# A change to a kernel

A Trainium2 kernel in raw Bass. Each change is traced through the code before it is run; then its result is given, and at the end why.

## The inputs

From the reference program:

~~~python
D_MODEL = 2048
BATCH = 1
SEQ = 256
DEPTH = 2
N_MIXERS = 2
N_A_LAYERS = (DEPTH + 1) // 2
N_B_LAYERS = DEPTH // 2
SWA_HEADS = 32
SWA_KV_HEADS = 4
SWA_HEAD_DIM = D_MODEL // SWA_HEADS
SWA_GROUP = SWA_HEADS // SWA_KV_HEADS
SWA_WINDOW = 128
SWA_BLOCK = SWA_WINDOW
SWA_QKV_COLS = (SWA_HEADS + 2 * SWA_KV_HEADS) * SWA_HEAD_DIM
DIFF_HEADS = 16
DIFF_HEAD_DIM = D_MODEL // (2 * DIFF_HEADS)
DIFF_V_DIM = 2 * DIFF_HEAD_DIM
Q_BLOCK = 128
MEM_LEN = 256
X_HEADS = 4
X_HEAD_DIM = 128
X_WIDTH = X_HEADS * X_HEAD_DIM
D_FF = 5632
CONV_WIDTH = 3
RMS_EPS = 1e-6
NEG_INF = -1e30
kernel_name = "hybrid_swa_sink_diffattn_memxattn_convffn"
_drawn_inputs = setup_inputs
def setup_inputs(seed: int = 0) -> dict:
    key = jax.random.key(seed)
    ks = iter(jax.random.split(key, 32))
    f32 = jnp.float32
    def normal(shape, scale):
        return jax.random.normal(next(ks), shape, f32) * scale
    def gain(shape):
        return 1.0 + normal(shape, 0.02)
    out_scale = (2.0 * DEPTH) ** -0.5
    return {
        "x": normal((BATCH, SEQ, D_MODEL), 1.0),
        "mem": normal((BATCH, MEM_LEN, D_MODEL), 1.0),
        "norm_mix": gain((DEPTH, D_MODEL)),
        "norm_cross": gain((DEPTH, D_MODEL)),
        "norm_mem": gain((DEPTH, D_MODEL)),
        "norm_ffn": gain((DEPTH, D_MODEL)),
        "norm_final": gain((D_MODEL,)),
        "swa_w_qkv": normal((N_A_LAYERS, D_MODEL, SWA_QKV_COLS), D_MODEL ** -0.5),
        "swa_w_o": normal((N_A_LAYERS, SWA_HEADS * SWA_HEAD_DIM, D_MODEL), (SWA_HEADS * SWA_HEAD_DIM) ** -0.5 * out_scale),
        "swa_sinks": normal((N_A_LAYERS, SWA_HEADS), 0.5),
        "diff_w_qkv": normal((N_B_LAYERS, D_MODEL, 3 * D_MODEL), D_MODEL ** -0.5),
        "diff_w_o": normal((N_B_LAYERS, DIFF_HEADS * DIFF_V_DIM, D_MODEL), (DIFF_HEADS * DIFF_V_DIM) ** -0.5 * out_scale),
        "diff_lambda_q1": normal((N_B_LAYERS, DIFF_HEAD_DIM), 0.1),
        "diff_lambda_k1": normal((N_B_LAYERS, DIFF_HEAD_DIM), 0.1),
        "diff_lambda_q2": normal((N_B_LAYERS, DIFF_HEAD_DIM), 0.1),
        "diff_lambda_k2": normal((N_B_LAYERS, DIFF_HEAD_DIM), 0.1),
        "diff_subln": gain((N_B_LAYERS, DIFF_V_DIM)),
        "x_w_q": normal((DEPTH, D_MODEL, X_WIDTH), D_MODEL ** -0.5),
        "x_w_kv": normal((DEPTH, D_MODEL, 2 * X_WIDTH), D_MODEL ** -0.5),
        "x_w_o": normal((DEPTH, X_WIDTH, D_MODEL), X_WIDTH ** -0.5 * out_scale),
        "ffn_w_up": normal((DEPTH, D_MODEL, 2 * D_FF), D_MODEL ** -0.5),
        "ffn_conv_w": normal((DEPTH, CONV_WIDTH, 2 * D_FF), CONV_WIDTH ** -0.5),
        "ffn_conv_b": normal((DEPTH, 2 * D_FF), 0.02),
        "ffn_w_down": normal((DEPTH, D_FF, D_MODEL), D_FF ** -0.5 * out_scale),
    }
def setup_inputs(seed=0):
    import zlib
    import numpy as np
    out = dict(_drawn_inputs(seed))
    spreads = {}
    factors = {'norm_mix': 4.917,
     'norm_cross': 8.0,
     'norm_mem': 8.0,
     'norm_ffn': 4.617,
     'norm_final': 2.787,
     'swa_sinks': 3.119,
     'diff_lambda_q2': 8.0,
     'diff_subln': 8.0,
     'ffn_conv_b': 4.715}
    for name, (base, spread) in spreads.items():
        noise = np.random.default_rng([zlib.crc32(name.encode()), seed]).standard_normal(out[name].shape)
        drawn = base * np.exp(spread * noise) if base else spread * noise
        out[name] = __import__('jax').numpy.asarray(drawn.astype(out[name].dtype))
    for name, factor in factors.items():
        out[name] = (out[name] * factor).astype(out[name].dtype)
    return out
~~~

## The kernel

This version passes the check below. Parts that the changes do not touch are left out, as marked.

~~~python
import math
from contextlib import ExitStack
import concourse.bass as bass
from concourse import mybir
F32 = mybir.dt.float32
F32R = mybir.dt.float32r
ALU = mybir.AluOpType
ACT = mybir.ActivationFunctionType
AX_X = mybir.AxisListType.X
P = 128
D_MODEL = 2048
SEQ = 256
# ... lines 13 to 17 left out
SWA_HEADS, SWA_KV, SWA_DIM, SWA_WINDOW = 32, 4, 64, 128
SWA_GROUP = SWA_HEADS // SWA_KV
DIFF_HEADS, DIFF_DIM = 16, 64
DIFF_GROUP = 4
# ... lines 22 to 24 left out
FF_CH = D_FF // P
FF_STEPS = FF_CH // 4
EPS = 1e-6
LAMBDA_INIT = 0.8 - 0.6 * math.exp(-0.3 * 1)
# ... lines 29 to 34 stand in the diff
B_FF = [B_X[0] + 2, None]
B_DIFF = B_FF[0] + 3 * FF_STEPS
B_X[1] = B_DIFF + 12 + 4
B_FF[1] = B_X[1] + 2
# ... lines 39 to 43 left out
def trunk(nc, x, mem, norm_mix, norm_cross, norm_mem, norm_ffn, norm_final,
# ... lines 45 to 48 left out
    with ExitStack() as ctx:
        def sb(name, shape, dt=F32):
            return ctx.enter_context(nc.sbuf_tensor(name, shape, dt))
# ... lines 52 to 58 left out
        xhi, xlo = xx[:, :, 0], xx[:, :, 1]
        work = sb("work", [P, 4, 4, SEQ])
        oo = sb("oo", [P, 4, 2, SEQ], F32R)
        ohi, olo = oo[:, :, 0], oo[:, :, 1]
        ckv = sb("ckv", [P, DEPTH, 2, 4 * SEQ])
        pbuf = sb("pbuf", [P, 2, 768])
        ptbuf = sb("ptbuf", [P, 2, 512])
        rstd = sb("rstd", [P, 2, SEQ])
        rcol = sb("rcol", [P, 2, TB])
        ident = sb("ident", [P, P])
        ones = sb("ones", [P, P])
        dist_swa = sb("dist_swa", [P, 3 * P])
        dist_diff = sb("dist_diff", [P, 3 * P])
# ... lines 72 to 80 stand in the diff
        warm = sb("warm", [P, R_FINAL + 1, 2])
        nlam = sb("nlam", [P, 1])
        stat = sb("stat", [P, 2, 5, 4])
        memT = work[:].rearrange("p a c t -> p (a c) t")
# ... lines 85 to 92 stand in the diff
        u_sb, yg_sb, yu_sb = work[:, 0], work[:, 1], work[:, 2]
        ck = [ckv[:, l, 0].rearrange("p (c t) -> p c t", c=4) for l in range(DEPTH)]
        cv = [ckv[:, l, 1].rearrange("p (b n) -> p b n", b=2) for l in range(DEPTH)]
        cross_p = work[:, 1:3].rearrange("p a c t -> p (a c t)").rearrange("p (j n) -> p j n", j=X_HEADS)
# ... lines 97 to 103 left out
        pair = [ctx.enter_context(nc.psum_tensor(f"pair{i}", [P, 1024], F32)) for i in range(4)]
        PA, PB, PC, PD = pair
        GATE_BANKS = [p[:, 512 * i:512 * i + 512] for p in (PA, PB) for i in range(2)]
        UP_BANKS = [p[:, 512 * i:512 * i + 512] for p in (PC, PD) for i in range(2)]
        pt_ps, pv_ps = PD[:, 0:512], PD[:, 512:768]
# ... lines 109 to 120 left out
        units_used = sem("units_used")
# ... lines 122 to 139 left out
        mem_kv = sem("mem_kv")
# ... lines 141 to 158 left out
        swa = Sems("swa", MIXER)
# ... lines 160 to 166 left out
        def hi_unit(act, b4, j):
            if isinstance(b4, int) and 4 * b4 + j >= UNITS:
                return
            s = j % SLOTS
            act.wait_ge(raw_landed[s], b4 * 16 + 16 * (j // 4 + 1))
            if not (isinstance(b4, int) and 4 * b4 + j < SLOTS):
                act.wait_ge(units_used, b4 * 4 + j - SLOTS + 1)
            act.activation(whi[:, s], raw[:, s], ACT.Copy).then_inc(hi_ready, 1)
        def lo_unit(dve, b4, j):
            if isinstance(b4, int) and 4 * b4 + j >= UNITS:
                return
            s = j % SLOTS
            dve.wait_ge(hi_ready, b4 * 4 + j + 1)
            dve.tensor_tensor(wlo[:, s], raw[:, s], whi[:, s].bitcast(F32), ALU.subtract)\
               .then_inc(lo_ready, 1)
# ... lines 182 to 195 left out
        def square_quarter(act, r, src, cg):
            if cg >= 2 and r < 2:
                act.wait_ge(sq_added, 3 * r + cg - 1)
            part = src[:, 4 * cg:4 * cg + 4].rearrange("p c t -> p (c t)")
# ... lines 200 to 241 left out
        def proj_unit(pe, b4, j, dst, ahi, alo, kq, first, last, cols=4):
            s = j % SLOTS
            pe.wait_ge(lo_ready, b4 * 4 + j + 1)
            for m in range(cols):
                for k in range(4):
                    w = slice(m * P, (m + 1) * P)
                    ins = triple(pe, dst[:, m * SEQ:(m + 1) * SEQ], whi[:, s, k, w], wlo[:, s, k, w],
                                 ahi[:, 4 * kq + k], alo[:, 4 * kq + k],
                                 start=first and m % 2 == 0 and k == 0, stop=last and k == 3)
            return ins
        def wide_unit(pe, b4, j, banks, act2, kq, last, added=None, count=None):
# ... lines 253 to 272 left out
        def token_unit(pe, b4, j, dst, kq, first, last, c0=0, n=512):
# ... lines 274 to 282 left out
        def scaled_by_rstd(dve, dst, src, r, factor=1.0):
# ... lines 284 to 288 left out
        def add_to_h(dve, src, nb):
            part = h[:, 4 * nb:4 * nb + 4].rearrange("p c t -> p (c t)")
            return dve.tensor_tensor(part, part, src, ALU.add)
        def scale_out(eng, b, nb):
            eng.wait_ge(rcol_ready, 4 + b)
            eng.wait_ge(y_ready, 4 * b + nb + 1)
            part = y_tokens[nb][:, b]
# ... lines 296 to 302 left out
        def _(sp):
            def load(b4, j, src):
                if isinstance(b4, int) and 4 * b4 + j < SLOTS:
                    sp.wait_ge(turned, 4 if j < 2 else 8)
                else:
                    sp.wait_ge(lo_ready, b4 * 4 + j - SLOTS + 1)
                sp.dma_start(raw[:, j % SLOTS], src).then_inc(raw_landed[j % SLOTS], 16)
            def by_rows(w):
                return w.rearrange("(k p) n -> p k n", p=P)
            sp.dma_start(ident[:], const_ident).then_inc(ident_landed, 16)
# ... lines 313 to 315 left out
            for i, src in enumerate((mem[0, 0:P], mem[0, P:2 * P], x[0, 0:P], x[0, P:2 * P])):
                sp.dma_start(raw[:, i], src.rearrange("p (k n) -> p k n", k=4)).then_inc(tokens_landed[i], 16)
            for l in range(DEPTH):
                w = by_rows(x_w_kv[l])
                for nb in range(2):
                    for kq in range(KQ):
                        load(B_MEM + 2 * l + nb, kq, w[:, 4 * kq:4 * kq + 4, 512 * nb:512 * nb + 512])
            def column_block(b4, w, nb, j0=0, step=1):
                for kq in range(KQ):
                    load(b4, j0 + step * kq, w[:, 4 * kq:4 * kq + 4, 512 * nb:512 * nb + 512])
# ... lines 326 to 345 stand in the diff
                    load(B_X[l] + 1, nb, by_rows(x_w_o[l])[:, :, 512 * nb:512 * nb + 512])
                wu, wd = by_rows(ffn_w_up[l]), by_rows(ffn_w_down[l])
                column_block(B_FF[l], wu, 0)
                column_block(B_FF[l] + 1, wu, FF_STEPS)
                with sp.Fori(1, FF_STEPS) as i:
                    gcol = sp.snap(i * 512)
                    ucol = sp.snap(i * 512 + D_FF)
                    drow = sp.snap(i * 4 - 4)
# ... lines 354 to 363 left out
            wq, wo = by_rows(diff_w_qkv[0]), by_rows(diff_w_o[0])
# ... lines 365 to 367 left out
            with sp.Fori(1, 3) as g:
                qcol = sp.snap(g * 512 + 512)
                kcol = sp.snap(g * 512 + 512 + D_MODEL)
                vcol = sp.snap(g * 512 + 512 + 2 * D_MODEL)
                orow = sp.snap(g * 4 - 4)
                b4 = g * 4 + (B_DIFF + 2)
                for j in range(8):
                    i = j // 2
                    if j % 2 == 0:
                        src = wq[:, 4 * i:4 * i + 4, bass.ds(qcol, 512)]
                    else:
                        src = wo[:, bass.ds(orow, 4), 512 * i:512 * i + 512]
# ... lines 380 to 416 left out
        def _(pe):
# ... lines 418 to 437 left out
            def turn_tables():
              pe.wait_ge(consts_landed, 16 * 10)
              pe.wait_ge(x_copied, 4)
              for l in range(DEPTH):
                for w in range(4):
                    c0 = 256 + (4 * l + w) * P
                    n = 4 * l + w
                    dst = PC[:, n * 88:(n + 1) * 88] if n < 4 else PD[:, (n - 4) * 88:(n - 3) * 88]
# ... lines 446 to 449 left out
            for l in range(DEPTH):
# ... lines 451 to 461 left out
                if l == 1:
                    pe.wait_ge(mem_kv, 2)
                for kq in range(KQ):
                    ins = token_unit(pe, B_MEM + 2 * l + 1, kq, PB, kq, kq == 0, kq == 3)
                    ins.then_inc(units_used, 1)
                    if l == 0 and kq == 1:
                        turn_rstd(pe, R_MEM)
            Q0, Q1 = slice(0, P), slice(P, 2 * P)
            for kq in range(KQ):
                pe.wait_ge(x_lo, 4 * X_MIX[0] + kq + 1)
                if kq == 0:
                    pe.wait_ge(mem_kv, 3)
                proj_unit(pe, B_SWA, kq, PD, xhi, xlo, kq, kq == 0, kq == 3, cols=2)
                token_unit(pe, B_SWA, kq, PD[:, 512:1024], kq, kq == 0, kq == 3, c0=256, n=256)\
                    .then_inc(units_used, 1)
            pe.wait_ge(rcol_ready, 1)
            ssq_matmul(pe, R_MIX[0])
            for kq in range(KQ):
                ins = proj_unit(pe, B_SWA + 1, kq, PA, xhi, xlo, kq, kq == 0, kq == 3)
# ... lines 481 to 498 stand in the diff
                    pe.wait_ge(s["pT_evac"], g * per + j)
                for src_cols, dst_cols in blocks:
# ... lines 501 to 554 stand in the diff
                    pe.wait_ge(s["h_added"], 11 + nb)
                ins = proj_part(pe, b4, nb, pair[nb], last_ohi, last_olo, k)
                if k == 3:
                    ins.then_inc(units_used, 1)
            def last_blocks(s, b4):
                for nb, k in ((0, 2), (1, 2), (0, 3), (1, 3)):
                    last_part(s, b4, nb, k)
                for nb in (2, 3):
# ... lines 563 to 572 stand in the diff
            FOUR = [(slice(b * 256 + k * P, b * 256 + (k + 1) * P), slice(k * 256 + b * P, k * 256 + (b + 1) * P))
                    for b in range(2) for k in range(2)]
            def cross(l):
                s = crs[l]
                prev = (swa, dif)[l]
                def cross_scores(j):
                    pe.wait_ge(s["q_evac"], j // 2 + 1)
                    if j == 0:
                        pe.wait_ge(prev["h_added"], 16)
# ... lines 582 to 585 left out
                    ins.then_inc(s["scores"], 1)
                def cross_pv(j):
                    pe.wait_ge(s["pT_evac"], j + 1)
                    if j == 1:
                        pe.wait_ge(s["exped"], 1)
                    if j >= 2:
                        pe.wait_ge(s["o_lo"], j - 1)
# ... lines 593 to 759 left out
            def diff_scores(g, j):
# ... lines 761 to 767 left out
                for m in range(2):
                    half = slice(64 * m, 64 * m + 64)
                    dst = PC[:, 512 * m:512 * m + 384]
# ... lines 771 to 773 left out
            def diff_pv(g, j):
# ... lines 775 to 777 left out
                pT = ptbuf[:, j % 2]
# ... lines 779 to 862 left out
        def _(act):
# ... lines 864 to 879 left out
            for t in range(16):
# ... lines 881 to 884 left out
                if 5 <= t < 9:
                    act.wait_ge(units_used, t)
# ... lines 887 to 894 left out
                if t >= 13:
                    act.wait_ge(units_used, t)
                    x_hi_quarter(act, h, G_MIX[0], t - 13)
            act.wait_ge(units_used, 16)
            x_hi_quarter(act, h, G_MIX[0], 3)
            for t in range(8):
                hi_unit(act, B_SWA, t + AHEAD)
                if t == 4:
                    root(act, R_MIX[0])
            def evac_probs(s, g, per, j, n):
                act.wait_ge(s["pT"], g * per + j + 1)
# ... lines 906 to 925 stand in the diff
                    act.wait_ge(s["h_added"], g * 4)
                act.activation(ohi[:], o_sb, ACT.Copy).then_inc(s["o_hi"], 1)
            def o_hi_half(s, i):
                if s is swa:
                    act.wait_ge(s["o_evac"], 12 + 2 * i + 2)
                else:
# ... lines 932 to 964 stand in the diff
                    act.wait_ge(s["h_added"], added + nb + 1)
                    x_hi_quarter(act, h, col, nb)
                    square_quarter(act, r, h, nb)
                act.activation(warm[:, r, 0:1], ones[:, 0:1], ACT.Sqrt)
            final_blocks(swa, B_SWA + 8, X_CROSS[0], R_CROSS[0], G_CROSS[0], 12)
            def cross(l):
                s = crs[l]
                def exp(j):
                    act.wait_ge(s["negmax"], j + 1)
                    for b in range(TB):
                        cols, i = slice(b * 256, b * 256 + 256), 2 * (j // 2) + b
                        ins = act.activation(cross_p[:, j, cols], cross_s[j][:, cols], ACT.Exp,
                                             bias=stat[:, j % 2, 1, i:i + 1],
                                             accum_out=stat[:, j % 2, 2, i:i + 1])
                    ins.then_inc(s["exped"], 1)
                def o_hi(j):
                    act.wait_ge(s["pv"], j + 1)
                    act.activation(ohi[:, j], cross_o[j % 2], ACT.Copy).then_inc(s["o_hi"], 1)
# ... lines 983 to 1000 left out
            def final_rows():
                hi_unit(act, B_FF[1] + 3 * FF_STEPS - 1, AHEAD)
                act.activation(warm[:, R_FINAL, 0:1], ones[:, 0:1], ACT.Sqrt)
                for b in range(TB):
                    for nb in range(4):
                        act.wait_ge(part_added, 4 * b + nb + 1)
                        act.activation(squared[b][:, 512 * nb:512 * nb + 512], h_tokens[nb][:, b], ACT.Square,
                                       accum_out=stat[:, b, 2, nb:nb + 1]).then_inc(part_squared, 1)
# ... lines 1009 to 1012 left out
            def mlp(l):
                s = ffn[l]
                def low_part(n, done, p):
# ... lines 1016 to 1018 left out
                    for i in range(2):
                        src = p[i][:].rearrange("p (m a t) -> p m a t", m=2, a=2)[:, :, 1]
# ... lines 1021 to 1092 left out
            def diff_exp(g, j):
                a = j % 2
                act.wait_ge(dif["negmax"], g * 4 + j + 1)
                for m in range(2):
                    for b, cols in enumerate((slice(384 * m, 384 * m + P), slice(384 * m + P, 384 * m + 3 * P))):
                        i = 2 * m + b
                        ins = act.activation(pbuf[:, a, cols], pbuf[:, a, cols], ACT.Exp,
                                             bias=stat[:, a, 1, i:i + 1], accum_out=stat[:, a, 2, i:i + 1])
# ... lines 1101 to 1154 left out
            def half_root(i):
                act.wait_ge(dif["o_var"], GROUPS + i)
                part = q_flat[:, 512 * i:512 * i + 512]
# ... lines 1158 to 1177 left out
        def _(dve):
# ... lines 1179 to 1239 left out
            for t in range(8):
                lo_unit(dve, B_SWA, t + AHEAD)
                if t == 4:
# ... lines 1243 to 1245 left out
                    for kv in range(SWA_KV):
                        src = slice(64 * (kv % 2), 64 * (kv % 2) + 64)
# ... lines 1248 to 1250 left out
                if t == 7:
                    copy_rcol(dve, R_MIX[0])
                    dve.wait_ge(rcol_ready, 2)
                    for b in range(TB):
                        ins = dve.tensor_scalar(swa_v[:, b], PD[:, 512 + b * 256:512 + (b + 1) * 256],
                                                rcol[:, 1, b:b + 1], None, ALU.mult)
                    ins.then_inc(swa["k_evac"], 1)
            def evac_q(s, g, done, factor):
                dve.wait_ge(units_used, done)
                scaled_by_rstd(dve, q_sb, PA[:], 1, factor).then_inc(s["q_evac"], 1)
            def swa_queries(i, done):
# ... lines 1262 to 1301 stand in the diff
            def o_lo_half(s, i):
                part = slice(2 * i, 2 * i + 2)
                dve.wait_ge(s["o_hi"], GROUPS + i)
                dve.tensor_tensor(last_olo[:, part], o_sb[:, part], last_ohi[:, part].bitcast(F32),
                                  ALU.subtract).then_inc(s["o_lo"], 1)
# ... lines 1307 to 1355 stand in the diff
                    part = h[:, 4 * nb + 2 * i:4 * nb + 2 * i + 2]
                    ins = dve.tensor_tensor(part, part, p[i][:].rearrange("p (m a t) -> p m a t", m=2, a=2)[:, :, 0],
                                            ALU.add)
                ins.then_inc(s["h_half"], 1)
                dve.wait_ge(s["h_half"], count)
                for i in range(2):
                    part = h[:, 4 * nb + 2 * i:4 * nb + 2 * i + 2]
                    ins = dve.tensor_tensor(part, part, p[i][:].rearrange("p (m a t) -> p m a t", m=2, a=2)[:, :, 1],
                                            ALU.add)
                ins.then_inc(s["h_added"], 1)
# ... lines 1366 to 1381 left out
            def cross(l):
# ... lines 1383 to 1390 left out
                def maxima(j):
                    cols = slice(2 * (j // 2), 2 * (j // 2) + 2)
# ... lines 1393 to 1399 left out
                def normalize(j):
# ... lines 1401 to 1405 left out
                    for b in range(TB):
                        part = cross_p[:, j, b * 256:(b + 1) * 256]
                        ins = dve.tensor_scalar(part, part, stat[:, j % 2, 4, c0 + b:c0 + b + 1], None, ALU.mult)
                    ins.then_inc(s["p_ready"], 1)
                def o_lo(j):
# ... lines 1411 to 1435 left out
            def final_rows():
                dve.wait_ge(final_gain_landed, 16)
                for b in range(TB):
                    for nb in range(4):
                        part = h_tokens[nb][:, b]
# ... lines 1441 to 1462 left out
            def mlp(l):
                s = ffn[l]
                def evac_u(n, side, chunk, p):
# ... lines 1466 to 1469 left out
                    for i in range(2):
                        high = p[i][:].rearrange("p (m a t) -> p m a t", m=2, a=2)[:, :, 0]
                        part = u_sb[:, 2 * i:2 * i + 2]
# ... lines 1473 to 1555 left out
            def evac_v(g, done):
                dve.wait_ge(units_used, done)
# ... lines 1558 to 1572 left out
            def diff_bias_max(g, j):
                a = j % 2
                n = g * 4 + j
                dve.wait_ge(dif["scores"], n + 1)
                if not isinstance(g, int) or 4 * g + j >= 2:
                    dve.wait_ge(dif["pT"], n - 1)
                if j == 0 and (not isinstance(g, int) or g >= 1):
# ... lines 1580 to 1586 stand in the diff
                for m in range(2):
                    dve.tensor_reduce(stat[:, a, 0, 2 * m:2 * m + 1], pbuf[:, a, 384 * m:384 * m + P], AX_X, ALU.max)
                    ins = dve.tensor_reduce(stat[:, a, 0, 2 * m + 1:2 * m + 2],
                                            pbuf[:, a, 384 * m + P:384 * m + 3 * P], AX_X, ALU.max)
                ins.then_inc(dif["maxed"], 1)
                dve.wait_ge(dif["maxed"], n + 1)
                dve.tensor_scalar(stat[:, a, 1, :], stat[:, a, 0, :], -1.0, None, ALU.mult)\
                   .then_inc(dif["negmax"], 1)
            def diff_combine(g, j):
                a = j % 2
                n = g * 4 + j
                dve.wait_ge(dif["exped"], n + 1)
                dve.reciprocal(stat[:, a, 4, :], stat[:, a, 2, :]).then_inc(dif["recips"], 1)
                dve.wait_ge(dif["recips"], n + 1)
                dve.tensor_scalar(stat[:, a, 3, 0:2], stat[:, a, 4, 2:4], nlam[:], None, ALU.mult)\
                   .then_inc(dif["summed"], 1)
                dve.wait_ge(dif["summed"], n + 1)
# ... lines 1604 to 1613 left out
                ins.then_inc(dif["p_ready"], 1)
            def diff_norm_first(g):
                dve.wait_ge(dif["o_ssq"], g + 1)
                dve.wait_ge(dif["pv"], g * 4 + 4)
                dve.tensor_scalar(ssum, PC[:], 1.0 / P, EPS, ALU.mult, ALU.add).then_inc(dif["o_var"], 1)
            def diff_norm_last(g):
                dve.wait_ge(dif["o_root"], g + 1)
                dve.reciprocal(ssum, ssum).then_inc(dif["o_rstd"], 1)
                dve.wait_ge(dif["o_rstd"], g + 1)
                flat = o_sb.rearrange("p c t -> p (c t)")
                dve.scalar_tensor_tensor(out=flat, in0=flat, scalar=subln[:], in1=ssum, op0=ALU.mult,
                                         op1=ALU.mult).then_inc(dif["o_normed"], 1)
# ... lines 1626 to 1632 stand in the diff
                    lo_unit(dve, b4, j0 + t + AHEAD)
                    if t == (4 if behind else 3):
                        diff_norm_first(g)
                        diff_norm_last(g)
                    if t == 4:
                        evac_k(g + 1, b4 * 4 + j0 + 4)
                    if t == 5:
                        o_lo_all(dif, g)
# ... lines 1641 to 1661 left out
            def half_norm_last(i):
                part = q_flat[:, 512 * i:512 * i + 512]
# ... lines 1664 to 1692 left out
        "x_w_q", "x_w_kv", "x_w_o", "ffn_w_up", "ffn_conv_w", "ffn_conv_b", "ffn_w_down"]
def shape_constants():
    import numpy as np
    row = np.arange(P)[:, None]
# ... lines 1697 to 1703 stand in the diff
        "const_dist_swa": near.astype(np.float32),
        "const_dist_diff": far.astype(np.float32),
        "const_slopes": np.tile(np.array(slopes, np.float32), (P, 1)),
    }
# ... lines 1708 to 1722 left out
~~~

## The check

Each version is built for the chip and then run in the instruction-level simulator with its race detector on. The run must end, and the outputs must be finite and agree with the reference within bounds. A version can fail by a data race, a semaphore race, a deadlock, NaN or inf, wrong values, a read of memory that it has not written, or a refusal by the build. The simulator fills memory that was never written with NaN and refuses most reads of bytes that still belong to an earlier tile.

## Change 1, to the kernel above

~~~diff
--- before.py
+++ after.py
@@ -29,6 +29,14 @@
 MASKED = -1e34
 SLOTS = 4
 AHEAD = 3
+SWA_PAIRS = SWA_HEADS // 2
+GROUP_PAIRS = SWA_GROUP // 2
+Q_UNITS, O_UNITS = 4 * (SWA_KV - 1), 4 * SWA_KV
+O_LAG = GROUP_PAIRS + 1
+def q_index(n):
+    return n + max(0, n - 1 - O_LAG)
+def o_index(m):
+    return m + min(m + O_LAG + 2, Q_UNITS)
 B_MEM = 0
 B_SWA = B_MEM + 2 * DEPTH
 B_X = [B_SWA + 5 + 4, None]
@@ -72,9 +80,9 @@
         gains = sb("gains", [P, P])
         conv = sb("conv", [P, DEPTH, 4, 2 * FF_CH])
         cs = sb("cs", [P, 2, 4, 4])
-        slopes = sb("slopes", [P, 12])
+        slopes = sb("slopes", [P, SWA_HEADS + DIFF_GROUP])
         sinks = sb("sinks", [P, SWA_HEADS])
-        sinkg = sb("sinkg", [P, SWA_GROUP])
+        neg_sinks = sb("neg_sinks", [P, SWA_HEADS])
         subln = sb("subln", [P, 1])
         lamv = sb("lamv", [P, 4, DIFF_DIM])
         lams = sb("lams", [P, 4])
@@ -85,8 +93,7 @@
         q_sb, k_sb, v_sb, o_sb = (work[:, i] for i in range(4))
         v_flat = work[:, 2].rearrange("p c t -> p (c t)")
         swa_v = v_flat[:, 0:512].rearrange("p (b n) -> p b n", b=2)
-        swa_kg = v_flat[:, 512:768]
-        swa_vg = v_flat[:, 768:896].rearrange("p (b n) -> p b n", b=2)
+        pair_probs = [pbuf[:, i].rearrange("p (i n) -> p i n", i=2) for i in range(2)]
         diff_v = v_flat.rearrange("p (b n) -> p b n", b=2)
         last_ohi, last_olo = xhi[:, CH - 4:CH], xlo[:, CH - 4:CH]
         q_flat, k_flat = (work[:, i].rearrange("p c t -> p (c t)") for i in range(2))
@@ -326,20 +333,17 @@
             wq, wo = by_rows(swa_w_qkv[0]), by_rows(swa_w_o[0])
             column_block(B_SWA, wq, 4)
             column_block(B_SWA + 1, wq, 0)
-            column_block(B_SWA + 2, wq, 1)
-            with sp.Fori(1, 3) as g:
-                qcol = sp.snap(g * 512 + 512)
-                orow = sp.snap(g * 4 - 4)
-                for j in range(8):
-                    i = j // 2
-                    if j % 2 == 0:
-                        src = wq[:, 4 * i:4 * i + 4, bass.ds(qcol, 512)]
-                    else:
-                        src = wo[:, bass.ds(orow, 4), 512 * i:512 * i + 512]
-                    load(g * 2 + (B_SWA + 1), j, src)
-            for g in (2, 3):
-                for nb in range(4):
-                    load(B_SWA + 5 + g, nb, wo[:, 4 * g:4 * g + 4, 512 * nb:512 * nb + 512])
+            for n in range(5):
+                g, kq = 1 + n // 4, n % 4
+                load(B_SWA + 2, q_index(n), wq[:, 4 * kq:4 * kq + 4, 512 * g:512 * g + 512])
+            for p in range(4, SWA_PAIRS + 1 + 4):
+                n, m = p + 1, p - O_LAG
+                if n < Q_UNITS:
+                    g, kq = 1 + n // 4, n % 4
+                    load(B_SWA + 2, q_index(n), wq[:, 4 * kq:4 * kq + 4, 512 * g:512 * g + 512])
+                if 0 <= m < O_UNITS:
+                    g, nb = m // 4, m % 4
+                    load(B_SWA + 2, o_index(m), wo[:, 4 * g:4 * g + 4, 512 * nb:512 * nb + 512])
             def cross_and_ffn(l):
                 column_block(B_X[l], by_rows(x_w_q[l]), 0)
                 for nb in range(4):
@@ -481,18 +485,20 @@
                 ins.then_inc(units_used, 1)
                 if kq == 1:
                     turn_rstd(pe, R_MIX[0])
-            def swa_scores(g, j):
-                if j % 4 == 0:
-                    pe.wait_ge(swa["q_evac"], g * 2 + j // 4 + 1)
-                if j == 0:
-                    pe.wait_ge(swa["group_ready"], g + 1)
-                if not isinstance(g, int) or 8 * g + j >= 2:
-                    pe.wait_ge(swa["biased"], g * 8 + j - 1)
-                half = slice(64 * (j % 2), 64 * (j % 2) + 64)
-                dst = PC[:, 512 * (j % 2):512 * (j % 2) + 384]
-                pe.matmul(dst[:, 0:P], q_sb[half, j // 2, Q0], swa_kg[half, 0:P], start=True, stop=True)
-                pe.matmul(dst[:, P:3 * P], q_sb[half, j // 2, Q1], swa_kg[half, :], start=True, stop=True)\
-                  .then_inc(swa["scores"], 1)
+            def swa_scores(p):
+                g, c = p // GROUP_PAIRS, p % GROUP_PAIRS
+                if c % 2 == 0:
+                    pe.wait_ge(swa["q_evac"], 2 * g + c // 2 + 1)
+                if p >= 1:
+                    pe.wait_ge(swa["biased"], p)
+                halves = [slice(64 * i, 64 * i + 64) for i in range(2)]
+                for i, half in enumerate(halves):
+                    pe.matmul(PC[:, 512 * i:512 * i + P], q_sb[half, c, Q0], k_sb[half, g, 0:P],
+                              start=True, stop=True)
+                for i, half in enumerate(halves):
+                    ins = pe.matmul(PC[:, 512 * i + P:512 * i + 3 * P], q_sb[half, c, Q1], k_sb[half, g, :],
+                                    start=True, stop=True)
+                ins.then_inc(swa["scores"], 1)
             def turn_probs(s, g, per, j, src, blocks):
                 pe.wait_ge(s["p_ready"], g * per + j + 1)
                 if not isinstance(g, int) or per * g + j >= 1:
@@ -501,54 +507,72 @@
                     ins = pe.transpose(pt_ps[:, dst_cols], src[:, src_cols], ident[:])
                 ins.then_inc(s["pT"], 1)
             THREE = [(slice(i * P, (i + 1) * P),) * 2 for i in range(3)]
-            def swa_pv(g, j):
-                pe.wait_ge(swa["pT_evac"], g * 8 + j + 1)
-                if j % 2 == 0 and (not isinstance(g, int) or 8 * g + j >= 2):
-                    pe.wait_ge(swa["o_evac"], g * 4 + j // 2)
-                half = slice(64 * (j % 2), 64 * (j % 2) + 64)
-                pT = ptbuf[:, j % 2]
-                pe.matmul(pv_ps[half, 0:P], swa_vg[:, 0], pT[:, 0:P], start=True, stop=True)
-                pe.matmul(pv_ps[half, P:2 * P], swa_vg[:, 0], pT[:, P:2 * P], start=True, stop=False)
-                pe.matmul(pv_ps[half, P:2 * P], swa_vg[:, 1], pT[:, 2 * P:3 * P], start=False, stop=True)\
-                  .then_inc(swa["pv"], 1)
+            def swa_turn(p, i):
+                pe.wait_ge(swa["p_ready"], 2 * p + i + 1)
+                if 2 * p + i >= 1:
+                    pe.wait_ge(swa["pT_evac"], 2 * p + i)
+                for b in range(3):
+                    ins = pe.transpose(pt_ps[:, b * P:(b + 1) * P], pair_probs[p % 2][:, i, b * P:(b + 1) * P],
+                                       ident[:])
+                ins.then_inc(swa["pT"], 1)
+            def swa_pv(p):
+                g = p // GROUP_PAIRS
+                v = slice(g * SWA_DIM, (g + 1) * SWA_DIM)
+                pe.wait_ge(swa["pT_evac"], 2 * p + 2)
+                if p >= 1:
+                    pe.wait_ge(swa["o_evac"], p)
+                halves = [slice(64 * i, 64 * i + 64) for i in range(2)]
+                for i, half in enumerate(halves):
+                    pe.matmul(pv_ps[half, 0:P], swa_v[:, 0, v], ptbuf[:, i, 0:P], start=True, stop=True)
+                for i, half in enumerate(halves):
+                    pe.matmul(pv_ps[half, P:2 * P], swa_v[:, 0, v], ptbuf[:, i, P:2 * P], start=True, stop=False)
+                for i, half in enumerate(halves):
+                    ins = pe.matmul(pv_ps[half, P:2 * P], swa_v[:, 1, v], ptbuf[:, i, 2 * P:3 * P],
+                                    start=False, stop=True)
+                ins.then_inc(swa["pv"], 1)
+            def swa_q_unit(n):
+                if n % 4 == 0:
+                    pe.wait_ge(swa["q_evac"], 2 * (n // 4) + 2)
+                proj_unit(pe, B_SWA + 2, q_index(n), PA, xhi, xlo, n % 4, n % 4 == 0, n % 4 == 3)\
+                    .then_inc(units_used, 1)
+            def swa_o_unit(m):
+                if m == 0:
+                    pe.wait_ge(mem_kv, 4)
+                if m % 4 == 0:
+                    pe.wait_ge(swa["o_lo"], m // 4 + 1)
+                if m >= 1:
+                    pe.wait_ge(swa["h_added"], m)
+                proj_unit(pe, B_SWA + 2, o_index(m), PB, ohi, olo, 0, True, True).then_inc(units_used, 1)
             def o_unit(s, g, b4, j, nb, with_q):
                 if nb == 0:
                     pe.wait_ge(s["o_lo"], g)
-                    if s is swa:
-                        pe.wait_ge(mem_kv, 4)
-                    else:
-                        pe.wait_ge(s["k_evac"], g)
+                    pe.wait_ge(s["k_evac"], g)
                 elif with_q:
                     pe.wait_ge(s["h_added"], g * 4 - 4 + nb)
                 elif nb >= 2:
                     pe.wait_ge(s["h_added"], g * 4 - 5 + nb)
                 proj_unit(pe, b4, j, PB if with_q else pair[nb % 2], ohi, olo, 0, True, True)\
                     .then_inc(units_used, 1)
-            def swa_group(g, with_q, with_o):
-                b4 = g * 2 + (B_SWA + 1) if with_o else B_SWA + 2
-                if with_o and not with_q:
-                    b4 = B_SWA + 7
-                for j in range(8):
-                    swa_scores(g, j)
-                    if j % 2 == (0 if with_o else 1) and with_q:
-                        if j < 2:
-                            pe.wait_ge(swa["q_evac"], g * 2 + 2)
-                        proj_unit(pe, b4, j if with_o else j // 2, PA, xhi, xlo, j // 2, j < 2, j >= 6)\
-                            .then_inc(units_used, 1)
-                    if j % 2 == 1 and with_o:
-                        o_unit(swa, g, b4, j if with_q else j // 2, j // 2, with_q)
-                    if j >= 1:
-                        turn_probs(swa, g, 8, j - 1, pbuf[:, (j - 1) % 2], THREE)
-                    if j >= 2:
-                        swa_pv(g, j - 2)
-                if with_q:
-                    turn_probs(swa, g, 8, 7, pbuf[:, 1], THREE)
-                    swa_pv(g, 6)
-                    swa_pv(g, 7)
-            swa_group(0, True, False)
-            with pe.Fori(1, 3) as g:
-                swa_group(g, True, True)
-            swa_group(3, False, True)
+            pe.wait_ge(swa["k_evac"], 1)
+            swa_scores(0)
+            swa_q_unit(0)
+            for p in range(SWA_PAIRS + 1):
+                if p + 1 < SWA_PAIRS:
+                    swa_scores(p + 1)
+                if p >= 1:
+                    swa_turn(p - 1, 1)
+                if p + 1 < Q_UNITS:
+                    swa_q_unit(p + 1)
+                    if p >= 1:
+                        swa_pv(p - 1)
+                    swa_turn(p, 0)
+                    if p >= O_LAG:
+                        swa_o_unit(p - O_LAG)
+                else:
+                    swa_o_unit(p - O_LAG)
+                    swa_pv(p - 1)
+                    if p < SWA_PAIRS:
+                        swa_turn(p, 0)
             def last_part(s, b4, nb, k):
                 pe.wait_ge(s["o_lo"], GROUPS + k // 2)
                 if k == 0:
@@ -563,10 +587,7 @@
                     proj_unit(pe, b4, nb, pair[nb], last_ohi, last_olo, 0, True, True)\
                         .then_inc(units_used, 1)
             last_part(swa, B_SWA + 8, 0, 0)
-            turn_probs(swa, 3, 8, 7, pbuf[:, 1], THREE)
-            swa_pv(3, 6)
             last_part(swa, B_SWA + 8, 1, 0)
-            swa_pv(3, 7)
             last_part(swa, B_SWA + 8, 0, 1)
             last_part(swa, B_SWA + 8, 1, 1)
             last_blocks(swa, B_SWA + 8)
@@ -906,20 +927,29 @@
                 if not isinstance(g, int) or per * g + j >= 2:
                     act.wait_ge(s["pv"], g * per + j - 1)
                 act.activation(ptbuf[:, j % 2, 0:n], pt_ps[:, 0:n], ACT.Copy).then_inc(s["pT_evac"], 1)
-            def swa_exp(g, j):
-                a = j % 2
-                act.wait_ge(swa["negmax"], g * 8 + j + 1)
-                act.activation(pbuf[:, a, 0:P], pbuf[:, a, 0:P], ACT.Exp, bias=stat[:, a, 1, 0:1],
-                               accum_out=stat[:, a, 2, 0:1])
-                act.activation(pbuf[:, a, P:3 * P], pbuf[:, a, P:3 * P], ACT.Exp, bias=stat[:, a, 1, 1:2],
-                               accum_out=stat[:, a, 2, 1:2])
-                act.activation(stat[:, a, 3, 0:2], stat[:, a, 1, 0:2], ACT.Exp, bias=sinkg[:, j:j + 1])\
-                   .then_inc(swa["exped"], 1)
-            def swa_o_evac(g, c):
-                act.wait_ge(swa["pv"], g * 8 + 2 * c + 2)
-                if c == 0 and (not isinstance(g, int) or g >= 1):
-                    act.wait_ge(swa["o_lo"], g)
-                act.activation(o_sb[:, c], pv_ps, ACT.Copy).then_inc(swa["o_evac"], 1)
+            def swa_exp(p):
+                a = p % 2
+                act.wait_ge(swa["negmax"], p + 1)
+                for i in range(2):
+                    probs = pair_probs[a][:, i]
+                    act.activation(probs[:, 0:P], probs[:, 0:P], ACT.Exp, bias=stat[:, a, 1, 2 * i:2 * i + 1],
+                                   accum_out=stat[:, a, 2, 2 * i:2 * i + 1])
+                    act.activation(probs[:, P:3 * P], probs[:, P:3 * P], ACT.Exp,
+                                   bias=stat[:, a, 1, 2 * i + 1:2 * i + 2],
+                                   accum_out=stat[:, a, 2, 2 * i + 1:2 * i + 2])
+                    ins = act.activation(stat[:, a, 3, 2 * i:2 * i + 2], stat[:, a, 1, 2 * i:2 * i + 2], ACT.Exp,
+                                         bias=sinks[:, 2 * p + i:2 * p + i + 1])
+                ins.then_inc(swa["exped"], 1)
+            def swa_pT_evac(p, i):
+                act.wait_ge(swa["pT"], 2 * p + i + 1)
+                if p >= 1:
+                    act.wait_ge(swa["pv"], p)
+                act.activation(ptbuf[:, i, 0:3 * P], pt_ps[:, 0:3 * P], ACT.Copy).then_inc(swa["pT_evac"], 1)
+            def swa_o_evac(p):
+                act.wait_ge(swa["pv"], p + 1)
+                if p >= GROUP_PAIRS and p % GROUP_PAIRS == 0:
+                    act.wait_ge(swa["o_lo"], p // GROUP_PAIRS)
+                act.activation(o_sb[:, p % GROUP_PAIRS], pv_ps, ACT.Copy).then_inc(swa["o_evac"], 1)
             def o_hi_all(s, g, src_ready):
                 act.wait_ge(s[src_ready], g * 4 + 4 if src_ready == "o_evac" else g + 1)
                 if not isinstance(g, int) or g >= 1:
@@ -932,33 +962,27 @@
                     act.wait_ge(s["o_normed"], GROUPS + i)
                 act.activation(last_ohi[:, 2 * i:2 * i + 2], o_sb[:, 2 * i:2 * i + 2], ACT.Copy)\
                    .then_inc(s["o_hi"], 1)
-            def swa_group(g, with_q, with_o):
-                b4 = g * 2 + (B_SWA + 1) if with_o else B_SWA + 2
-                if with_o and not with_q:
-                    b4 = B_SWA + 7
-                for j in range(8):
-                    if with_q and with_o:
-                        hi_unit(act, b4, j + AHEAD)
-                    elif j % 2 == (0 if with_q else 1):
-                        hi_unit(act, b4, j // 2 + AHEAD)
-                    if j >= 4 and j % 2 == 0:
-                        swa_o_evac(g, (j - 4) // 2)
-                    swa_exp(g, j)
-                    if j == 7 and not with_q:
-                        o_hi_half(swa, 0)
-                    if j >= 1:
-                        evac_probs(swa, g, 8, j - 1, 3 * P)
-                swa_o_evac(g, 2)
-                evac_probs(swa, g, 8, 7, 3 * P)
-                swa_o_evac(g, 3)
-                if with_q:
-                    o_hi_all(swa, g, "o_evac")
-                else:
-                    o_hi_half(swa, 1)
-            swa_group(0, True, False)
-            with act.Fori(1, 3) as g:
-                swa_group(g, True, True)
-            swa_group(3, False, True)
+            swa_exp(0)
+            hi_unit(act, B_SWA + 2, q_index(0) + AHEAD)
+            for p in range(SWA_PAIRS + 1):
+                if p >= 1:
+                    swa_pT_evac(p - 1, 1)
+                if p + 1 < Q_UNITS:
+                    hi_unit(act, B_SWA + 2, q_index(p + 1) + AHEAD)
+                if p + 1 < SWA_PAIRS:
+                    swa_exp(p + 1)
+                if p + 1 >= Q_UNITS:
+                    hi_unit(act, B_SWA + 2, o_index(p - O_LAG) + AHEAD)
+                if p >= 1:
+                    swa_o_evac(p - 1)
+                if p < SWA_PAIRS:
+                    swa_pT_evac(p, 0)
+                if p in (4, 8, 12):
+                    o_hi_all(swa, p // 4 - 1, "o_evac")
+                if p in (14, 16):
+                    o_hi_half(swa, p // 2 - 7)
+                if p >= O_LAG and p + 1 < Q_UNITS:
+                    hi_unit(act, B_SWA + 2, o_index(p - O_LAG) + AHEAD)
             def final_blocks(s, b4, n, r, col, added):
                 for nb in range(4):
                     hi_unit(act, b4, nb + AHEAD)
@@ -1262,40 +1286,38 @@
                 dve.wait_ge(units_used, done)
                 scaled_by_rstd(dve, q_sb[:, 2 * i:2 * i + 2], PA[:, 512 * i:512 * i + 512], 1,
                                SWA_DIM ** -0.5).then_inc(swa["q_evac"], 1)
-            def swa_prepare(g):
-                dve.tensor_copy(swa_kg.rearrange("p (a t) -> p a t", a=1), k_sb[:, bass.ds(g, 1)])
-                dve.tensor_copy(swa_vg, swa_v[:, :, bass.ds(g * SWA_DIM, SWA_DIM)])
-                if not (isinstance(g, int) and g == 0):
-                    dve.tensor_scalar(slopes[:, 0:8], slopes[:, 0:8], 0.25, None, ALU.mult)
-                dve.tensor_copy(sinkg[:], sinks[:, bass.ds(g * 8, 8)]).then_inc(swa["group_ready"], 1)
-            def swa_bias_max(g, j):
-                a = j % 2
-                n = g * 8 + j
-                dve.wait_ge(swa["scores"], n + 1)
-                if not isinstance(g, int) or 8 * g + j >= 2:
-                    dve.wait_ge(swa["pT"], n - 1)
-                dve.scalar_tensor_tensor(out=pbuf[:, a, 0:384], in0=dist_swa[:], scalar=slopes[:, j:j + 1],
-                                         in1=PC[:, 512 * a:512 * a + 384], op0=ALU.mult, op1=ALU.add)\
-                   .then_inc(swa["biased"], 1)
-                dve.wait_ge(swa["biased"], n + 1)
-                dve.tensor_reduce(stat[:, a, 0, 0:1], pbuf[:, a, 0:P], AX_X, ALU.max)
-                dve.tensor_reduce(stat[:, a, 0, 1:2], pbuf[:, a, P:3 * P], AX_X, ALU.max)\
+            def swa_bias_max(p):
+                a = p % 2
+                dve.wait_ge(swa["scores"], p + 1)
+                if p >= 2:
+                    dve.wait_ge(swa["pT"], 2 * p - 2)
+                for i in range(2):
+                    ins = dve.scalar_tensor_tensor(out=pair_probs[a][:, i], in0=dist_swa[:],
+                                                   scalar=slopes[:, 2 * p + i:2 * p + i + 1],
+                                                   in1=PC[:, 512 * i:512 * i + 384], op0=ALU.mult, op1=ALU.add)
+                ins.then_inc(swa["biased"], 1)
+                dve.wait_ge(swa["biased"], p + 1)
+                maxima = stat[:, a, 0].rearrange("p (i b) -> p i b", i=2)
+                dve.tensor_reduce(maxima[:, :, 0], pair_probs[a][:, :, 0:P], AX_X, ALU.max)
+                dve.tensor_reduce(maxima[:, :, 1], pair_probs[a][:, :, P:3 * P], AX_X, ALU.max)\
                    .then_inc(swa["maxed"], 1)
-                dve.wait_ge(swa["maxed"], n + 1)
-                dve.tensor_scalar(stat[:, a, 1, 0:2], stat[:, a, 0, 0:2], sinkg[:, j:j + 1], -1.0,
-                                  ALU.max, ALU.mult).then_inc(swa["negmax"], 1)
-            def swa_normalize(g, j):
-                a = j % 2
-                n = g * 8 + j
-                dve.wait_ge(swa["exped"], n + 1)
-                dve.tensor_tensor(stat[:, a, 2, 0:2], stat[:, a, 2, 0:2], stat[:, a, 3, 0:2], ALU.add)\
-                   .then_inc(swa["summed"], 1)
-                dve.wait_ge(swa["summed"], n + 1)
-                dve.reciprocal(stat[:, a, 4, 0:2], stat[:, a, 2, 0:2]).then_inc(swa["recips"], 1)
-                dve.wait_ge(swa["recips"], n + 1)
-                dve.tensor_scalar(pbuf[:, a, 0:P], pbuf[:, a, 0:P], stat[:, a, 4, 0:1], None, ALU.mult)
-                dve.tensor_scalar(pbuf[:, a, P:3 * P], pbuf[:, a, P:3 * P], stat[:, a, 4, 1:2], None, ALU.mult)\
-                   .then_inc(swa["p_ready"], 1)
+                dve.wait_ge(swa["maxed"], p + 1)
+                dve.scalar_tensor_tensor(out=stat[:, a, 1].rearrange("p (i b) -> p i b", i=2), in0=maxima, scalar=-1.0,
+                                         in1=neg_sinks[:, 2 * p:2 * p + 2].rearrange("p (i b) -> p i b", b=1)
+                                             .broadcast_to([P, 2, 2]),
+                                         op0=ALU.mult, op1=ALU.min).then_inc(swa["negmax"], 1)
+            def swa_normalize(p):
+                a = p % 2
+                dve.wait_ge(swa["exped"], p + 1)
+                dve.tensor_tensor(stat[:, a, 2], stat[:, a, 2], stat[:, a, 3], ALU.add).then_inc(swa["summed"], 1)
+                dve.wait_ge(swa["summed"], p + 1)
+                dve.reciprocal(stat[:, a, 4], stat[:, a, 2]).then_inc(swa["recips"], 1)
+                dve.wait_ge(swa["recips"], p + 1)
+                for i in range(2):
+                    for b, cols in enumerate((slice(0, P), slice(P, 3 * P))):
+                        part = pair_probs[a][:, i, cols]
+                        ins = dve.tensor_scalar(part, part, stat[:, a, 4, 2 * i + b:2 * i + b + 1], None, ALU.mult)
+                    ins.then_inc(swa["p_ready"], 1)
             def o_lo_all(s, g):
                 dve.wait_ge(s["o_hi"], g + 1)
                 dve.tensor_tensor(olo[:], o_sb, ohi[:].bitcast(F32), ALU.subtract).then_inc(s["o_lo"], 1)
@@ -1307,49 +1329,35 @@
             def add_block(s, b4, j, src, nb):
                 dve.wait_ge(units_used, b4 * 4 + j + 1)
                 add_to_h(dve, src, nb).then_inc(s["h_added"], 1)
-            def swa_group(g, with_q, with_o):
-                b4 = g * 2 + (B_SWA + 1) if with_o else B_SWA + 2
-                if with_o and not with_q:
-                    b4 = B_SWA + 7
-                src = [PB, PB, PB, PB] if with_q else [PA, PB, PA, PB]
-                for j in range(8):
-                    if j >= 1:
-                        swa_normalize(g, j - 1)
-                    swa_bias_max(g, j)
-                    if with_o and j >= 2 and j % 2 == 0:
-                        add_block(swa, b4, j - 1 if with_q else j // 2 - 1, src[j // 2 - 1][:], j // 2 - 1)
-                    if with_q and with_o:
-                        lo_unit(dve, b4, j + AHEAD)
-                    elif j % 2 == (0 if with_q else 1):
-                        lo_unit(dve, b4, j // 2 + AHEAD)
-                if with_q and with_o:
-                    swa_queries(0, b4 * 4 + 7)
-                if not with_q:
-                    o_lo_half(swa, 0)
-                swa_normalize(g, 7)
-                if not with_o:
-                    swa_queries(0, b4 * 4 + 4)
-                if with_o:
-                    add_block(swa, b4, 7 if with_q else 3, src[3][:], 3)
-                if with_q:
-                    dve.wait_ge(swa["scores"], g * 8 + 8)
-                    swa_queries(1, b4 * 4 + (7 if with_o else 4))
-                if with_q:
-                    dve.wait_ge(swa["pv"], g * 8 + 8)
-                    dve.wait_ge(swa["exped"], g * 8 + 8)
-                    swa_prepare(g + 1)
-                    o_lo_all(swa, g)
-                else:
-                    o_lo_half(swa, 1)
             dve.wait_ge(consts_landed, 16 * 10)
+            dve.tensor_scalar(neg_sinks[:], sinks[:], -1.0, None, ALU.mult)
             dve.wait_ge(swa["k_evac"], 1)
-            swa_prepare(0)
             for i in range(2):
                 swa_queries(i, 4 * B_SWA + 8)
-            swa_group(0, True, False)
-            with dve.Fori(1, 3) as g:
-                swa_group(g, True, True)
-            swa_group(3, False, True)
+            swa_bias_max(0)
+            lo_unit(dve, B_SWA + 2, q_index(0) + AHEAD)
+            for p in range(SWA_PAIRS + 1):
+                m = p - O_LAG
+                if p + 1 < SWA_PAIRS:
+                    swa_bias_max(p + 1)
+                if p < SWA_PAIRS:
+                    swa_normalize(p)
+                if p + 1 < Q_UNITS:
+                    lo_unit(dve, B_SWA + 2, q_index(p + 1) + AHEAD)
+                if m >= 1:
+                    add_block(swa, B_SWA + 2, o_index(m - 1), PB[:], (m - 1) % 4)
+                if p + 1 < Q_UNITS and (p + 1) % 4 == 3:
+                    dve.wait_ge(swa["scores"], p + 2)
+                    for i in range(2):
+                        swa_queries(i, 4 * (B_SWA + 2) + q_index(p + 1) + 1)
+                if p in (5, 9, 13):
+                    o_lo_all(swa, p // 4 - 1)
+                if p >= O_LAG:
+                    lo_unit(dve, B_SWA + 2, o_index(m) + AHEAD)
+                if p == 15:
+                    o_lo_half(swa, 0)
+            add_block(swa, B_SWA + 2, o_index(11), PB[:], 3)
+            o_lo_half(swa, 1)
             def add_wide(s, b4, j, p, nb, count):
                 dve.wait_ge(units_used, b4 * 4 + j + 1)
                 for i in range(2):
@@ -1580,7 +1588,7 @@
                     dve.wait_ge(dif["o_ssq"], g)
                 for m in range(2):
                     ins = dve.scalar_tensor_tensor(out=pbuf[:, a, 384 * m:384 * m + 384], in0=dist_diff[:],
-                                                   scalar=slopes[:, 8 + j:9 + j],
+                                                   scalar=slopes[:, SWA_HEADS + j:SWA_HEADS + j + 1],
                                                    in1=PC[:, 512 * m:512 * m + 384], op0=ALU.mult, op1=ALU.add)
                 ins.then_inc(dif["biased"], 1)
                 dve.wait_ge(dif["biased"], n + 1)
@@ -1626,7 +1634,7 @@
             def beside_key_value_blocks(g, b4, j0, q_done, behind):
                 dve.wait_ge(dif["scores"], g * 4 + 4)
                 evac_q(dif, g, q_done, DIFF_DIM ** -0.5)
-                dve.tensor_scalar(slopes[:, 8:12], slopes[:, 8:12], 0.25, None, ALU.mult)\
+                dve.tensor_scalar(slopes[:, SWA_HEADS:], slopes[:, SWA_HEADS:], 0.25, None, ALU.mult)\
                    .then_inc(dif["group_ready"], 1)
                 dve.wait_ge(dif["group_ready"], g + 1)
                 for t in range(8):
@@ -1697,7 +1705,7 @@
     dist = np.concatenate([row - np.arange(P)[None], row + P - np.arange(2 * P)[None]], axis=1)
     far = np.where(dist >= 0, -dist, MASKED)
     near = np.where((dist >= 0) & (dist < SWA_WINDOW), -dist, MASKED)
-    slopes = [2.0 ** (-8.0 * (i + 1) / SWA_HEADS) for i in range(SWA_GROUP)]
+    slopes = [2.0 ** (-8.0 * (i + 1) / SWA_HEADS) for i in range(SWA_HEADS)]
     slopes += [2.0 ** (-8.0 * (i + 1) / DIFF_HEADS) for i in range(DIFF_GROUP)]
     return {
         "const_ident": np.eye(P, dtype=np.float32),
~~~

### Trace

1. The hunks in order.
   - Constants: SWA_PAIRS 16, GROUP_PAIRS 4, Q_UNITS 12, O_UNITS 16, O_LAG 5, plus `q_index` and `o_index`.
   - Buffers: `slopes` grows from 12 to 36 columns. `sinkg` (8) becomes `neg_sinks` (32). `swa_kg` and `swa_vg` go and `pair_probs` views of `pbuf` arrive. Growth is 192 bytes per partition.
   - SP: straight-line loads into `raw` slots replace the Fori.
   - PE: `swa_scores(p)` writes both banks of PC. `swa_pv` is rewritten for pairs; `swa_turn`, `swa_q_unit` (PA) and `swa_o_unit` (PB) are new. `o_unit` loses its swa branch, and two late turn/pv calls go.
   - ACT: `swa_exp`, `swa_pT_evac`, `swa_o_evac` and a new order of `hi_unit` and `o_hi_all`.
   - DVE: pairwise bias, maximum and normalize; a new order of `lo_unit`, `add_block`, `swa_queries` and `o_lo_all`.
   - Diff layer: slope columns 32 to 35. The constant table has 32 + 4 entries.

2. Unit numbering. `q_index` gives 0..6 for n = 0..6, then 8, 10, 12, 14, 16 for n = 7..11. `o_index` gives 7, 9, 11, 13, 15, 17 for m = 0..5, then 18..23 for m = 6..11 and 24..27 for m = 12..15. SP issues n = 0..4. Then p = 4 gives 5, p = 5 gives 6 and 7, p = 6 gives 8 and 9, p = 10 gives 16 and 17, p = 11 gives 18, and p = 20 gives 27. Every number comes once, in order. Unit 24 is unit 0 of `B_SWA + 8`, which `last_part` and `final_blocks` use. PE, ACT and DVE walk the same sequence, the last two three units ahead. The numbering closes.

3. Does k/v arrive before its first read? PE has `pe.wait_ge(swa["k_evac"], 1)` before `swa_scores(0)`. That increment sits on the last `swa_v` write, and the key evacuation is earlier on DVE. The old copy took `k_sb[:, g]` on all 128 partitions, so `k_sb[half, g]` names the same bytes. Closed.

4. Scores and `pbuf`. `swa_scores(p)` waits `biased >= p`, so PC has been read by `swa_bias_max(p-1)`. For p = 8 it needs `q_evac >= 5`; DVE trips 2 and 6 bring it to 4 and 6. `swa_bias_max(8)` waits `pT >= 14`, which is both turns of pair 6, the last user of slot 0. Trip 6 rewrites `q_sb` after `scores >= 8`, the last read for group 1. Closed.

5. PV. `swa_pT_evac(8, 0)` waits `pv >= 8`, so pair 7 has finished with `ptbuf`. `swa_pv(8)` waits `pT_evac >= 18` and `o_evac >= 8`. `pt_ps` and `pv_ps` lie in different banks of PD. The interleaved accumulations use partitions 0-63 and 64-127. The Trainium skill (PSUM) says a first matmul clears bits only in the quadrants it writes, so one half's start leaves the other half's partial sum alone.

6. Operand legality. The maximum/sink `scalar_tensor_tensor` reads three SBUF views, all starting at partition 0. The bias one has one PSUM tensor input. `neg_sinks` is written on DVE before `swa_queries` increments `q_evac`. PE waits on that before `scores`, and DVE waits on `scores` before the first read, so the same-engine read is ordered through a semaphore. Closed.

7. The three queues, loop trip p below 11.
   - PE: scores(p+1), turn(p-1,1), q(p+1), pv(p-1), turn(p,0), o(p-5).
   - ACT: pT_evac(p-1,1), hi(q(p+1)+3), exp(p+1), o_evac(p-1), pT_evac(p,0), `o_hi_all` when p is 4, 8 or 12, then hi(o(p-5)+3).
   - DVE: bias_max(p+1), normalize(p), lo(q(p+1)+3), add_block(p-6), queries, o_lo_all when p is 5, 9 or 13, then lo(o(p-5)+3).

8. First trips. In ACT trip 4, `o_hi_all(swa, 0, "o_evac")` needs only `o_evac >= 4`, met by the `swa_o_evac(3)` just issued; g = 0 skips the `h_added` wait. DVE trip 5 then meets `o_hi >= 1` and gives `o_lo = 1`. This frees `swa_o_evac(4)` in ACT trip 5 and `swa_o_unit(0)` on PE. No cycle there.

9. Is `o_hi_all` at p = 8 reachable the same way? Here g = 1, so `if not isinstance(g, int) or g >= 1:` leads to `act.wait_ge(s["h_added"], g * 4)`, a wait for 4. `add_block` does the incrementing: `if m >= 1: add_block(..., o_index(m - 1), ...)` with m = p - 5. DVE trip 6 gives 1, trip 7 gives 2, trip 8 gives 3 and trip 9 gives 4. ACT trip 8 therefore needs DVE to reach trip 9.

10. Can DVE leave trip 8? Its last instruction is `lo_unit(dve, B_SWA + 2, o_index(m) + AHEAD)` with m = 3: `o_index(3)` = 3 + min(10, 12) = 13, so j = 16. B_SWA is 4, so the base is 24 and the wait is `hi_ready >= 24 + 16 + 1 = 41`.

11. Who makes `hi_ready` 41? Unit 16 is hi(o(3)+3), issued by ACT in trip 8 under `if p >= O_LAG and p + 1 < Q_UNITS`. That line stands after `if p in (4, 8, 12): o_hi_all(...)`. The early ACT unit of trip 8 is `q_index(9) + 3 = 15`, which takes the count only to 40. ACT is stopped at `h_added >= 4`, so 41 never comes. DVE stops at 41 and never issues `add_block` for block 3.

12. Could `h_added` be ahead by another route? `final_blocks(swa, ..., 12)` waits `added + nb + 1`, `last_part` waits `11 + nb`, and cross attention waits 16. These fit twelve `add_block` increments plus four from the last blocks, so no extra one precedes trip 9. Could `hi_ready` be ahead? Unit j is waited for as `b4 * 4 + j + 1` and each `hi_unit` adds one, so no.

13. Do the queues get as far as trip 8? PE trip 7 ends with o(2), which waits `h_added >= 2`, given in DVE trip 7. PE trip 8 runs q(9), unit 12, and o(3), unit 13, whose low parts came in DVE trips 6 and 7. o(3) waits `h_added >= 3`, given in DVE trip 8 before the blocked line. ACT reaches `o_hi_all` after pT_evac(8,0), whose turn needs only normalize(8). Everything before the cycle proceeds. PE then stops in trip 9: scores(10) needs `biased >= 10`, which holds, and turn(8,1) can follow, but ACT never issues pT_evac(8,1).

14. Remaining places. Trip 12 issues its high unit before `o_hi_all(swa, 2)`, so the same knot is absent there. The halves at p = 14 and 16 come after their units too. The diff slopes move from columns 8..11 to 32..35 in both table and reads.

15. Weighing. The accesses traced up to trip 8 are ordered. The cycle is ACT `h_added >= 4`, DVE block 3 behind `hi_ready >= 41`, and ACT unit 16 behind the first wait. It rests on program order within two queues and on semaphore counts, so it holds on every schedule. The forecast is that the run stops in the sliding-window attention at pair 8 with ACT and DVE waiting on each other.

Verdict before the run: it deadlocks (chance of passing: 3 in 100).

### Result

The version deadlocked.

~~~text
DeadlockException: Deadlock detected!
simulate(): machine quiescent with 7 timeline(s) still parked — deadlock:
  Core 0: DVE waits for ACT, ACT waits for DVE.
  The program has branches, so an instruction said to be still to come may never run.
  Core 0: DVE is stuck at I-12299 (TensorTensor, kernel.py:187): hi_ready (Sem114) is 40 and must be >= 41. ACT I-10509 (Activation, kernel.py:181) would add 1, but comes 2 instructions after I-10506, where ACT is stuck; 171 more instructions would add to it.
  Core 0: ACT is stuck at I-10506 (Activation, kernel.py:957): swa_h_added (Sem153) is 3 and must be >= 4. DVE I-12321 (TensorTensor, kernel.py:298) would add 1, but comes 14 instructions after I-12299, where DVE is stuck; 12 more instructions would add to it.
  Core 0: SP is stuck at I-150 (DMACopy, kernel.py:316): lo_ready (Sem115) is 40 and must be >= 41. DVE I-12299 (TensorTensor, kernel.py:187) would add 1, but DVE is stuck at it; 171 more instructions would add to it.
  Core 0: PE is stuck at I-2776 (EventSemaphore, just before kernel.py:526): swa_pT_evac (Sem163) is 17 and must be >= 18. ACT I-10512 (Activation, kernel.py:947) would add 1, but comes 4 instructions after I-10506, where ACT is stuck; 14 more instructions would add to it.
  Core 0: PL is stuck at I-713 (DMACopy, kernel.py:417): cross1_pv (Sem218) is 0 and must be >= 4. PE I-8340 (Matmult, kernel.py:615) would add 1, but comes 5228 instructions after I-2776, where PE is stuck; 3 more instructions would add to it.
~~~

## Trying a fix

Steps 9 to 11 found this. ACT I-10506 is the wait of `o_hi_all(swa, 1, "o_evac")`, with `swa_h_added` 3 of 4; DVE I-12299 wants unit 16, with `hi_ready` 40 of 41. Placing it after trip 8's last high unit is too early: DVE trip 9 wants unit 17 before `add_block`.

~~~diff
--- before.py
+++ after.py
@@ -974,10 +974,10 @@
                 if p + 1 >= Q_UNITS:
                     hi_unit(act, B_SWA + 2, o_index(p - O_LAG) + AHEAD)
+                if p in (5, 9, 13):
+                    o_hi_all(swa, p // 4 - 1, "o_evac")
                 if p >= 1:
                     swa_o_evac(p - 1)
                 if p < SWA_PAIRS:
                     swa_pT_evac(p, 0)
-                if p in (4, 8, 12):
-                    o_hi_all(swa, p // 4 - 1, "o_evac")
                 if p in (14, 16):
                     o_hi_half(swa, p // 2 - 7)
~~~

In trip 9 ACT issues units 16 and 17 and `swa_exp(10)` before waiting for `h_added` 4, so DVE reaches `add_block` for block 3. The copy still precedes `swa_o_evac(8)`, which needs `o_lo` 2. Trips 5 and 13 count out alike, and `ohi` is still rewritten only after its readers. No count or buffer changes. The remaining risk is a fault in the later trips or left-out lines, which the first run never reached. Chance of passing: 85 in 100.

The patched version passed the check.

The run confirms that the moved copy ends the deadlock, with no second fault; the patched version was not run on a chip. The patch cures the fault and keeps the change. The copies of groups 0 and 2 move as well, which no run showed to be needed. The forecast's "In trip 9 ACT issues units 16 and 17" is wrong: unit 16 closes trip 8.

## Why change 1 failed

A wait, here one that guards a buffer's reuse, must not stand ahead of work in its own queue that is needed, directly or through other queues, before the counted increment can be made. This follows from each queue's program order. Before the change, ACT reached `o_hi_all(swa, g, "o_evac")` only after the `for j in range(8)` loop had issued the group's high units. DVE could therefore finish its low units and go on to the group's last `add_block`.

A chip would hang too. The cycle follows from the code's semaphore counts and queue order, and the Trainium skill's page on debugging hangs lists an unsatisfiable set of semaphore waits as a usual cause.

The trace in hindsight. The forecast was right, and steps 9 to 11 decided it. Step 13's stop on PE is also confirmed: it is the wait in `swa_pv(8)`. Its "whose turn needs only normalize(8)" is too narrow, since `swa_turn(8, 0)` also waits for `pT_evac` 16, but `swa_pT_evac(7, 1)` meets that earlier in ACT trip 8. Step 1 is false in "two late turn/pv calls go": three calls are removed, one `turn_probs` and two `swa_pv`. It changes nothing. Step 6 miscounts the operands of the maximum/sink `scalar_tensor_tensor`: it reads two SBUF views, `maxima` and the broadcast `neg_sinks`, with the immediate `scalar=-1.0`, and the third view, `stat[:, a, 1]`, is its output. That too has no bearing on the deadlock. Step 3 leans on the left-out key evacuation. Step 14's view that trip 12 has no such knot holds on paper, since unit 22 is issued first, but no run tested it: the first stopped earlier, and the patched version makes that copy in trip 13. The patched version's pass agrees with the conclusions of steps 3 to 6 on data and order, and with step 14 on the slope columns.

To carry over. When a loop is re-pipelined across engine queues, take each wait on another queue, such as one that guards a buffer's reuse, find the trip in which the other queue makes that increment, and check that this queue's remaining instructions of the current trip, and those of later trips up to that increment, are not needed to get there.
